# A change to a kernel

A Trainium2 kernel in raw Bass for eight cores. Each change is traced through the code before it is run; then its result is given, and at the end why.

## The inputs

From the reference program:

~~~python
D_MODEL = 1024
BATCH = 1
SEQ = 1024
DEPTH = 1
CHUNK = 64
LEFT_CHUNKS = 8
BAND = (LEFT_CHUNKS + 1) * CHUNK
REL_CLIP = 128
REL_TABLE = CHUNK + REL_CLIP
RWKV_HEAD_DIM = 64
RWKV_WIDTH = D_MODEL
RWKV_HEADS = RWKV_WIDTH // RWKV_HEAD_DIM
DECAY_LORA = 64
ICLR_LORA = 64
GATE_LORA = 160
RWKV_IN = 3 * RWKV_WIDTH + DECAY_LORA + ICLR_LORA + GATE_LORA
ATT_HEAD_DIM = 64
ATT_WIDTH = D_MODEL
ATT_HEADS = ATT_WIDTH // ATT_HEAD_DIM
IN_WIDTH = RWKV_IN + 3 * ATT_WIDTH + 2 * D_MODEL
MEM_TOKENS = 256
MEM_HEADS = 4
MEM_WIDTH = D_MODEL // 2
MEM_HEAD_DIM = MEM_WIDTH // MEM_HEADS
FFN_HIDDEN = ((8 * D_MODEL) // 3 + 255) // 256 * 256
NORM_EPS = 1e-6
GROUP_NORM_EPS = 64e-5
MASK_VALUE = -1e30
kernel_name = "hybrid_rwkv7_chunkattn_gated_block"
_drawn_inputs = setup_inputs
def setup_inputs(seed: int = 0) -> dict:
    key = jax.random.key(seed)
    ks = iter(jax.random.split(key, 48))
    def nrm(shape, scale):
        return jax.random.normal(next(ks), shape, jnp.float32) * scale
    def gain(width=D_MODEL):
        return 1.0 + nrm((DEPTH, width), 0.02)
    L = DEPTH
    return {
        "x": nrm((BATCH, SEQ, D_MODEL), 1.0),
        "mem": nrm((BATCH, MEM_TOKENS, D_MODEL), 1.0),
        "g_pre_mix": gain(),
        "g_post_mix": gain(),
        "w_in": nrm((L, D_MODEL, IN_WIDTH), D_MODEL ** -0.5),
        "shift_mix": jax.random.uniform(next(ks), (L, RWKV_IN), jnp.float32),
        "decay_base": jax.random.uniform(next(ks), (L, RWKV_WIDTH), jnp.float32, -6.0, -1.0),
        "decay_up": nrm((L, DECAY_LORA, RWKV_WIDTH), DECAY_LORA ** -0.5),
        "iclr_base": nrm((L, RWKV_WIDTH), 0.5),
        "iclr_up": nrm((L, ICLR_LORA, RWKV_WIDTH), ICLR_LORA ** -0.5),
        "gate_up": nrm((L, GATE_LORA, RWKV_WIDTH), GATE_LORA ** -0.5),
        "key_norm_scale": 0.85 + nrm((L, RWKV_WIDTH), 0.02),
        "key_iclr_scale": 1.0 + nrm((L, RWKV_WIDTH), 0.02),
        "bonus_scale": nrm((L, RWKV_HEADS, RWKV_HEAD_DIM), 0.1),
        "lnx_w": gain(RWKV_WIDTH),
        "lnx_b": nrm((L, RWKV_WIDTH), 0.02),
        "rel_bias": nrm((L, ATT_HEADS, REL_TABLE), 0.1),
        "w_branch_a": nrm((L, RWKV_WIDTH, D_MODEL), RWKV_WIDTH ** -0.5),
        "w_branch_b": nrm((L, ATT_WIDTH, D_MODEL), ATT_WIDTH ** -0.5),
        "w_out": nrm((L, D_MODEL, D_MODEL), D_MODEL ** -0.5),
        "g_pre_cross": gain(),
        "g_post_cross": gain(),
        "g_mem": gain(),
        "w_q_mem": nrm((L, D_MODEL, MEM_WIDTH), D_MODEL ** -0.5),
        "w_kv_mem": nrm((L, D_MODEL, 2 * MEM_WIDTH), D_MODEL ** -0.5),
        "w_o_mem": nrm((L, MEM_WIDTH, D_MODEL), MEM_WIDTH ** -0.5),
        "g_pre_ffn": gain(),
        "g_post_ffn": gain(),
        "w_ffn_in": nrm((L, D_MODEL, 2 * FFN_HIDDEN), D_MODEL ** -0.5),
        "w_ffn_out": nrm((L, FFN_HIDDEN, D_MODEL), FFN_HIDDEN ** -0.5),
    }
def setup_inputs(seed=0):
    import zlib
    import numpy as np
    out = dict(_drawn_inputs(seed))
    spreads = {}
    factors = {'g_post_mix': 3.771,
     'key_norm_scale': 3.572,
     'key_iclr_scale': 3.351,
     'lnx_w': 3.913,
     'lnx_b': 3.724,
     'rel_bias': 5.006,
     'g_pre_cross': 4.537,
     'g_post_cross': 12.656,
     'g_mem': 2.949,
     'g_pre_ffn': 3.923,
     'g_post_ffn': 26.455}
    for name, (base, spread) in spreads.items():
        noise = np.random.default_rng([zlib.crc32(name.encode()), seed]).standard_normal(out[name].shape)
        drawn = base * np.exp(spread * noise) if base else spread * noise
        out[name] = __import__('jax').numpy.asarray(drawn.astype(out[name].dtype))
    for name, factor in factors.items():
        out[name] = (out[name] * factor).astype(out[name].dtype)
    return out
~~~

## The kernel

This version passes the check below. Parts that the changes do not touch are left out, as marked.

~~~python
from contextlib import ExitStack
import numpy as np
import concourse.bass as bass
from concourse import mybir
F32 = mybir.dt.float32
F32R = mybir.dt.float32r
ALU = mybir.AluOpType
ACT = mybir.ActivationFunctionType
AX = mybir.AxisListType
P = 128
CORES = 8
D = 1024
# ... lines 13 to 16 left out
PAIRS = D // P
# ... lines 18 to 25 left out
BAND = BANDT * P
# ... lines 27 to 48 left out
C_BLK = C_RST + HALF
C_N = C_BLK + PER
(MIX_R, MIX_K, MIX_V, DEC_B, ICL_B, KNS, KIS, BON) = range(8)
PP = 8
Q_PRE = PAIRS * PP
Q_LORA = Q_PRE + KT
Q_MEM = Q_LORA + 3
Q_N = Q_MEM + KT
PAIR_BLOCKS = ("k", "v", "ak", "av", "r", "aq")
WHOLE_BLOCKS = ("r", "aq")
LORA_BLOCKS = 3
BLOCK_ORDER = [(name, i) for i in range(PAIRS) for name in PAIR_BLOCKS]
BLOCK_ORDER[1:1] = [("l0", 0)]
BLOCK_ORDER += [(f"{name}{h}", PAIRS) for name in ("mk", "mv") for h in range(MH)]
BLOCK_ORDER += [("l1", PAIRS), ("l2", PAIRS)]
BLOCKS = len(BLOCK_ORDER)
SPLIT_BLOCKS = [(name, i) for name, i in BLOCK_ORDER if name not in WHOLE_BLOCKS]
SPLIT_NAMES = {name for name, _ in SPLIT_BLOCKS}
RAWS, SPLITS = 2, 2
SQRT_SET, SIGMOID_SET, EXP_SET, SILU_SET = "sqrt_and_others", "sigmoid_and_others", "natural_log_exp_and_others", "silu_and_others"
SLOTS = 18
# ... lines 70 to 83 stand in the diff
PE_LAST.update({13: ["wb13", "wb14", "wb15"]})
PARTS = {"k": 8, "v": 8, "ak": 4, "av": 4, "ga": 8, "gb": 8, "wb": 16}
GATE_UNITS, GATE_RING, B_UNITS = 16, 4, 8
ONE, X_, T_, U_ = "1", "X", "T", "U"
PLACES = {f"seq{n}": ["0"] for n in range(1, 15)}
PLACES.update({name: [ONE] for name in ("out", "bon", "r", "aq", "l1", "l2", "mk1", "mk3", "mv1", "mv3", "mV0", "mV1")})
PLACES.update({name: [X_] for name in ("k", "pT0", "pT1", "own", "kk", "TB", "TK", "D32", "ownF", "KE", "H", "mT0", "ga", "wb")})
PLACES.update({name: [T_] for name in ("A", "B", "v", "TQ", "X32", "F", "ownQ", "mT1", "gb")})
PLACES.update({name: [U_] for name in ("avT", "TV", "up0", "up1", "ak", "Y", "ownK", "QE", "mk0", "mk2", "mv0", "mv2")})
PLACES.update({name: ["0", ONE] for name in ("av", "l0")})
PLACES["sc"] = [U_, "0", ONE]
LATE_SPLITS = [SPLIT_BLOCKS.index((name, PAIRS)) for name in ("mk0", "mk1")]
INVERSE_OPS = 2 * B32 + 1
ITERATIONS = PAIRS + 2
def product_of(name):
    product = name.rstrip("0123456789")
    if product in PARTS:
        return product, name == f"{product}0", name == f"{product}{PARTS[product] - 1}"
    if name == "yv":
        return "Y", True, False
    return name, name != "Y", True
def steps_at(i, slot):
    scan, after = 1 <= i <= PAIRS, i >= 2
    found = PE_SCAN.get(slot, []) + PE_ATT.get(slot, []) if scan else []
    if i < PAIRS:
        found = found + (PE_UP if i else PE_UP_FIRST).get(slot, [])
    if i == PAIRS:
        found = found + PE_MEMORY.get(slot, [])
# ... lines 112 to 124 stand in the diff
    for i in range(ITERATIONS):
        for slot in range(SLOTS):
            for name in steps_at(i, slot):
                product, _, last = product_of(name)
                if last:
                    for place in PLACES[product]:
                        at[place] = at.get(place, 0) + 1
                        counts[place, product, i] = at[place]
    return counts
class Env:
    def __init__(self, nc, ctx):
        self.nc, self.ctx = nc, ctx
    def sb(self, name, shape, dt=F32, ctx=None):
        return (ctx or self.ctx).enter_context(self.nc.sbuf_tensor(name, shape, dt))
    def sem(self, *names):
        found = [self.ctx.enter_context(self.nc.semaphore(n)) for n in names]
        return found if len(found) > 1 else found[0]
def hybrid_block(nc, a, out):
    with ExitStack() as ctx:
        e = Env(nc, ctx)
        e.d, e.out = a, out
# ... lines 146 to 174 left out
def norm_phase(e):
    nc, d = e.nc, e.d
    with ExitStack() as ctx:
        xb = e.sb("x_tok", [P, NT, D], ctx=ctx)
        junk = e.sb("squares", [P, D], ctx=ctx)
# ... lines 180 to 236 left out
            for g in range(2):
                for kt in range(KT):
                    vec.wait_ge(hi_made, g * KT + kt + 1)
                    nc.vector.scalar_tensor_tensor(out=e.lo[:, kt, cols(g)], in0=bank(kt), scalar=e.par[:, Q_PRE + kt:Q_PRE + kt + 1],
                                                   in1=e.hi[:, kt, cols(g)].bitcast(F32), op0=ALU.mult, op1=ALU.subtract).then_inc(lo_made, 1)
        @block.gpsimd
        def _(pool):
            for b in range(SPLITS):
                pool.wait_ge(e.w_high, b + 1)
                nc.gpsimd.tensor_tensor(e.w_lo[:, b], e.w_raw[:, b], e.w_hi[:, b].bitcast(F32), ALU.subtract).then_inc(e.w_low, 1)
        @block.tensor
        def _(pe):
            pe.wait_ge(e.const_in, 16)
            for g in range(2):
                pe.wait_ge(x_normed, 4 * g + 4)
                for kt in range(KT):
                    if g:
                        pe.wait_ge(lo_made, kt + 1)
                    for t in range(4):
# ... lines 256 to 269 stand in the diff
POOL_NEXT = {11: ["b"], 12: ["bt"], 13: ["kq"], 14: ["kp", "kt"], 15: ["rt"], 16: ["bias"]}
SKEW_AT = 3
def cleared_at(slot):
    done = sum(n for at, n in LEVELS_AT.items() if at < slot)
    return range(done, done + LEVELS_AT.get(slot, 0))
def mix_phase(e, mix):
    nc, d = e.nc, e.d
    sb = lambda name, shape, dt=F32: e.sb(name, shape, dt, mix)
    counts = count_products()
    raw, whi, wlo = e.w_raw, e.w_hi, e.w_lo
    lora, a = e.mem_k, e.mem_v
    lup = sb("lora_up", [P, P])
    om = sb("one_minus", [P, Q_N])
    kz, vz, L = (sb(n, [P, SEQ]) for n in ("k_cm", "v_cm", "decay"))
    dec, kk = e.sg[:, 0], e.sg[:, 1]
    kq, bt, kt_ = (sb(n, [P, SEQ]) for n in ("kq", "bt", "kt"))
    rz, rk = (e.sgate[:, n] for n in range(2))
    lam_own = sb("decay_own", [P, P])
    rt = sb("rt_own", [P, 2, P])
    lam = sb("chunk_decay", [P, 3, NC])
# ... lines 290 to 299 left out
    GT, H = (sb(n, [P, 2, NT, N]) for n in ("chunk_map", "chunk_add"))
    st = sb("state", [P, 2, N])
    kT, vT, mask = (sb(n, [P, BAND]) for n in ("att_k", "att_v", "att_mask"))
    pr, bias = (sb(n, [P, 2, BAND]) for n in ("probs", "bias"))
# ... lines 304 to 338 left out
    om_made, scaled, tanh_made, sg_made = e.sem("om_made", "scaled", "tanh_made", "sg_made")
    scanned, exps, sq_made, ln_made, root_made, am_made, products, dec_set = e.sem("scanned", "exps", "sq_made", "ln_made", "root_made", "am_made", "products", "dec_set")
    a_copied, start_in, inv, t_set, yv_mm = e.sem("a_copied", "inv_start_in", "inverse", "t_set", "yv_mm")
# ... lines 342 to 346 left out
    SCALED = [(name, i) for name, i in BLOCK_ORDER if name in ("l0", "l1", "l2", "k", "v", "r")]
# ... lines 348 to 363 left out
    def gate_unit(u):
        if u % GATE_RING < RAWS:
            return halves(raw[:, u % GATE_RING].rearrange("p k n -> p (k n)"))
        if u % GATE_RING == RAWS:
            return halves(kk)
        return halves(dec if u < GATE_RING else flat(bias[:]))
    def gate_unit_used(eng, u):
        name, n = ("ga", u) if u < PARTS["ga"] else ("gb", u - PARTS["ga"])
        if n == PARTS[name] - 1:
            product_done(eng, name, PAIRS)
        else:
            eng.wait_ge(g_used, u + 1 - (name == "gb"))
    b_homes = [vz[:], L[:], bt[:], kq[:], kt_[:], flat(bias[:]), flat(A_lane[:]), kz[:]]
# ... lines 377 to 382 left out
    def _(sp):
# ... lines 384 to 394 left out
        def load_b_unit(n):
            if n == 0:
                product_done(sp, "TK", PAIRS)
            elif n == B_UNITS - 2:
                sp.wait_ge(inv, INVERSE_OPS * PAIRS)
            elif n == B_UNITS - 1:
                product_done(sp, "mV1", PAIRS)
            sp.dma_start(halves(b_homes[n]), halves(d["mix_units"][GATE_UNITS + n])).then_inc(b_in[n], 16)
        for b in range(RAWS, BLOCKS):
            if BLOCK_ORDER[b] == ("mk0", PAIRS):
# ... lines 405 to 418 left out
        for n in range(B_UNITS):
            load_b_unit(n)
    @block.gpsimd
    def _(pool):
        tt = nc.gpsimd.tensor_tensor
        def split(n):
            if n < len(SPLIT_BLOCKS):
                pool.wait_ge(w_hi, n + 1)
                product_done(pool, *SPLIT_BLOCKS[n - SPLITS])
                tt(wlo[:, n % SPLITS], loaded(pool, *SPLIT_BLOCKS[n]), whi[:, n % SPLITS].bitcast(F32), ALU.subtract).then_inc(w_lo, 1)
        def split_after(name, i):
            n = split_of(name, i) + SPLITS
            if n not in LATE_SPLITS:
                split(n)
        def next_pair(name, i):
            if name == "bias":
                pool.wait_ge(bias_in, 16 * (i + 1))
                pool.wait_ge(mask_in, 16)
                tt(bias[:], bias[:], many(mask[:], 2), ALU.add).then_inc(bias_masked, 1)
            elif name == "b":
# ... lines 439 to 444 stand in the diff
            elif name == "bt":
                pool.wait_ge(products, made("b", i))
                pool.wait_ge(exps, 4 * i + 4)
                tt(bt[:], bt[:], L[:], ALU.mult).then_inc(products, 1)
            elif name == "kq":
                if i:
                    filled_with(pool, "TQ", i)
                tt(kq[:], kk, dec, ALU.mult).then_inc(products, 1)
            elif name == "kp":
                pool.wait_ge(am_made, i + 1)
                tt(kz[:], kz[:], a[:], ALU.mult).then_inc(products, 1)
            elif name == "kt":
                pool.wait_ge(products, made("kp", i))
                if i:
                    filled_with(pool, "TK", i)
                tt(kt_[:], kz[:], L[:], ALU.mult).then_inc(products, 1)
            elif name == "rt":
                taken_out(pool, "r", i)
                tt(rt[:, i % 2], rz, lam_own[:], ALU.mult).then_inc(products, 1)
        tt(e.h_own[:], e.hi[:, :, OWN - 1:].bitcast(F32), e.lo[:, :, OWN - 1:].bitcast(F32), ALU.add).then_inc(own_made, 1)
        for i in range(ITERATIONS):
            for slot in range(SLOTS):
                if i < PAIRS:
                    for name in POOL_NEXT.get(slot, ()):
                        next_pair(name, i)
                if (i, slot) == (PAIRS, 8):
                    for n in LATE_SPLITS:
# ... lines 472 to 479 stand in the diff
        def project(name, i, kts, spans):
            n = split_of(name, i)
            s = n % SPLITS
            places, banks = PLACES[name], banks_of(name)
            if kts[0] == 0:
                pe.wait_ge(w_lo, n + 1)
            for kt in kts:
                for b, cols in enumerate(spans):
                    to = banks[b][:, 0:cols.stop - cols.start]
                    mm(to, whi[:, s, kt], e.hi[:, kt, cols], start=kt == 0, stop=False)
                    mm(to, whi[:, s, kt], e.lo[:, kt, cols], start=False, stop=False)
                    last = mm(to, wlo[:, s, kt], e.hi[:, kt, cols], start=False, stop=kt == KT - 1)
                    if kt == KT - 1 and (len(places) > 1 or b == len(spans) - 1):
                        last.then_inc(filled[places[b] if len(places) > 1 else places[0]], 1)
        of_rows = [(c, j, h) for first in (0, 1) for c in range(NT) for j, h in ((0, first), (1, 1 - first))]
        of_quarters = [(c, j, h) for c in range(NT) for j in range(2) for h in range(2)]
        all_but_last = lambda order: [(c, j, h) for c, j, h in order if (c, h) != (NT - 1, 1)]
        crossed = ((0, 0), (1, 1), (0, 1), (1, 0))
        def step(name, i):
            product, first, _ = product_of(name)
            if first:
                for place in PLACES[product]:
                    if counts[place, product, i] > 1:
                        pe.wait_ge(emptied[place], counts[place, product, i] - 1)
            part = int(name[len(name.rstrip("0123456789")):] or 0)
            one = lambda n: mm(*n, start=True, stop=True, skip_group_check=True)
            banks = banks_of(product)
            done = filled[PLACES[product][0]]
            if product in ("ga", "gb"):
                u = part + (PARTS["ga"] if product == "gb" else 0)
# ... lines 510 to 514 left out
                last.then_inc(done if part == PARTS[product] - 1 else g_used, 1)
            elif product == "wb":
# ... lines 517 to 520 left out
                if part == PARTS[product] - 1:
                    last.then_inc(done, 1)
            elif product in PARTS:
                n = KT // PARTS[product]
                spans = {"k": hs, "v": hs}
                recent = [slice(SEQ - BAND, SEQ - BAND // 2), slice(SEQ - BAND // 2, SEQ)]
                project(product, i, range(n * part, n * part + n), spans.get(product, recent))
            elif name in ("r", "aq"):
# ... lines 529 to 536 left out
            elif name in ("l1", "l2"):
                project(name, i, range(KT), [slice(SEQ - RECENT, SEQ)])
            elif name in ("mT0", "mT1"):
# ... lines 540 to 544 left out
            elif name[:2] in ("mk", "mv"):
                taken_out(pe, "mT0", i)
                taken_out(pe, "mT1", i)
                project(name, i, range(KT), [mem_cols])
            elif name in ("mV0", "mV1"):
                taken_out(pe, "mv2", i)
                taken_out(pe, "mv3", i)
# ... lines 552 to 554 left out
            elif name in ("up0", "up1"):
# ... lines 556 to 560 left out
            elif name == "kk":
                pe.wait_ge(sq_made, i + 1)
                for h in range(2):
                    last = mm(banks[h], ones, kk[:, hs[h]], start=True, stop=True)
# ... lines 565 to 568 left out
            elif name == "avT":
                taken_out(pe, "av", i - 1)
# ... lines 571 to 573 left out
            elif name == "sc":
                taken_out(pe, "ak", i - 1)
                taken_out(pe, "aq", i - 1)
# ... lines 577 to 594 left out
            elif name in ("TV", "TB", "TQ", "TK"):
                src = {"TB": bt, "TK": kt_, "TQ": kq, "TV": vz}[name]
                if name == "TV":
# ... lines 598 to 603 left out
            elif name[:3] == "seq":
# ... lines 605 to 607 left out
                for j in range(2):
                    state = H[rows[j], 0, 0, :] if c == 1 else st[rows[j], c % 2, :]
                    last = one((banks[0][rows[j], 0:N], GT[rows[j], c % 2, c // 2, :], state))
                last.then_inc(done, 1)
            elif name == "yv":
# ... lines 613 to 618 left out
            elif name == "Y":
                pe.wait_ge(yv_mm, i - 1)
                taken_out(pe, "ownQ", i - 1)
                taken_out(pe, f"seq{NC - 2}", i)
# ... lines 623 to 625 left out
            elif name == "A":
# ... lines 627 to 644 left out
            elif name == "X32":
                taken_out(pe, "A", i)
                pe.wait_ge(t_set, 2 * i)
# ... lines 648 to 651 left out
            elif name == "D32":
# ... lines 653 to 658 left out
            elif name == "F":
                taken_out(pe, "D32", i)
                taken_out(pe, "TB", i)
# ... lines 662 to 664 left out
            elif name == "ownF":
# ... lines 666 to 669 left out
            elif name == "KE":
                taken_out(pe, "F", i)
# ... lines 672 to 676 left out
            elif name == "ownK":
                taken_out(pe, "ownF", i)
# ... lines 679 to 682 left out
            elif name == "ownQ":
                taken_out(pe, "ownF", i)
                taken_out(pe, "TQ", i)
# ... lines 686 to 689 left out
            elif name == "QE":
                taken_out(pe, "F", i)
                taken_out(pe, "TQ", i)
# ... lines 693 to 695 left out
            elif name == "H":
                taken_out(pe, "KE", i)
                taken_out(pe, "TV", i)
# ... lines 699 to 703 left out
        for i in range(ITERATIONS):
            for slot in range(SLOTS):
                for name in steps_at(i, slot):
                    step(name, i)
    @block.scalar
    def _(act):
        go = nc.scalar.activation
        def load_bias(i):
            act.wait_ge(e.bias_out, 16 * (i + 1))
            act.dma_start(bias[:], e.bias_d[2 * i:2 * i + 2].rearrange("h p c -> p h c")).then_inc(bias_in, 16)
        def split(n):
# ... lines 715 to 717 left out
        def split_after(name, i):
            n = split_of(name, i) + SPLITS
            if n not in LATE_SPLITS:
                split(n)
# ... lines 722 to 727 left out
        def last_pair(name, i):
            part = int(name[-1]) if name[-1].isdigit() else 0
            if name in ("exp0", "exp1"):
                act.wait_ge(top_made, i)
                go(pr[:, part], pr[:, part], ACT.Exp, bias=less_top[:, part:part + 1], accum_out=sums[:, part:part + 1]).then_inc(probs_made, 1)
# ... lines 733 to 747 left out
        def scan(name, i):
            place = PLACES[name][0]
            filled_with(act, name, i)
            if name == "A":
                for q in range(BLK):
                    part = slice(q * B32, (q + 1) * B32)
                    at_ = q % PER * B32
                    go(A32[part], by_chunk(two_of(name)[part])[:, :, at_:at_ + B32], ACT.Copy).then_inc(a_copied, 1)
            elif name in ("TV", "TB", "TQ", "TK"):
                dst = {"TB": Bm, "TK": Km, "TQ": Qm, "TV": Vm}[name]
                if name == "TV":
                    go(tile(e.v_own, i - 1), tile(two_of(name), NT - 1), ACT.Copy).then_inc(v_kept, 1)
                go(wide(dst), two_of(name), ACT.Copy).then_inc(emptied[place], 1)
            elif name == "D32":
                for odd in odd_rows:
                    done = go(T[odd, :, 0:B32], by_chunk(two_of(name)[odd])[:, :, 0:B32], ACT.Copy)
                done.then_inc(emptied[place], 1)
            elif name == "F":
                go(wide(FA), two_of(name), ACT.Copy).then_inc(emptied[place], 1)
            elif name == "ownF":
                go(FO[:], by_bank(two_of(name))[:, :, 0:C], ACT.Copy).then_inc(emptied[place], 1)
            elif name == "Y":
                go(by_bank(tile(e.y_tok, i - 2)), by_bank(two_of(name))[:, :, 0:N], ACT.Copy).then_inc(emptied[place], 1)
        def next_pair(name, i):
            if name == "bias":
# ... lines 773 to 777 left out
            elif name == "l0":
# ... lines 779 to 781 left out
                done.then_inc(scaled, 1)
                split_after(name, i)
                taken_out(act, name, i)
                go(lora[0:N, :], lora[0:N, :], ACT.Tanh).then_inc(tanh_made, 1)
            elif name in ("up0", "up1"):
# ... lines 787 to 792 left out
                go(L[:, hs[part]], banks_of(name)[0], ACT.Sigmoid, bias=param(i, DEC_B))
                go(a[:, hs[part]], banks_of(name)[1], ACT.Sigmoid, bias=param(i, ICL_B)).then_inc(emptied[U_], 1)
                if part and i + 1 < PAIRS:
                    load_lora_up(i + 1)
            elif name in ("k", "v"):
                filled_with(act, name, i)
                act.wait_ge(om_made, 1)
                if i:
                    if name == "k":
                        act.wait_ge(products, made("rk", i - 1))
                    else:
                        filled_with(act, "TV", i)
                for h in range(2):
                    done = go((kz if name == "k" else vz)[:, hs[h]], banks_of(name)[h], ACT.Copy, scale=less(i, MIX_K if name == "k" else MIX_V))
                done.then_inc(scaled, 1)
                split_after(name, i)
            elif name == "r":
                filled_with(act, name, i)
                go(rz, one_of(name)[:, 1:P + 1], ACT.Copy, scale=less(i, MIX_R)).then_inc(scaled, 1)
            elif name in ("ak", "av"):
                filled_with(act, name, i)
                for h in range(2):
                    done = go((kT if name == "ak" else vT)[:, h * BAND // 2:(h + 1) * BAND // 2], banks_of(name)[h][:, 0:BAND // 2], ACT.Copy)
                    if name == "av":
# ... lines 817 to 823 stand in the diff
            elif name == "exps":
                act.wait_ge(scanned, 2 * i + 2)
                if i == 0:
                    act.wait_ge(dec_set, 1)
                nc.scalar.preload_act_table_set(EXP_SET)
                L3, dec3 = by_chunk(L[:]), by_chunk(dec)
                go(lam[:, i % 3, :], L3[:, :, C - 1], ACT.Exp, scale=-EXP_HALF).then_inc(exps, 1)
                go(dec3[:, :, 1:], L3[:, :, 0:C - 1], ACT.Exp, scale=-EXP_HALF).then_inc(exps, 1)
                go(lam_own[:], L[:, OWN:], ACT.Exp, scale=-EXP_HALF).then_inc(exps, 1)
                act.wait_ge(exps, 4 * i + 3)
                go(L[:], L[:], ACT.Exp, scale=EXP_HALF).then_inc(exps, 1)
            elif name == "sq":
                taken_out(act, "k", i)
                go(kk, kz[:], ACT.Square, scale=param(i, KNS)).then_inc(sq_made, 1)
            elif name == "root":
                taken_out(act, "kk", i)
                go(kk, kk, ACT.Ln).then_inc(ln_made, 1)
                act.wait_ge(ln_made, i + 1)
                go(kk, kk, ACT.Exp, scale=-0.5).then_inc(root_made, 1)
            elif name == "am":
                act.wait_ge(products, made("b", i))
                go(a[:], a[:], ACT.Identity, scale=param(i, KIS), bias=less(i, KIS)).then_inc(am_made, 1)
        def memory(name, i):
            part = int(name[-1]) if name[-1].isdigit() else 0
            if name == "load":
# ... lines 849 to 851 left out
            elif name == "squares":
# ... lines 853 to 857 left out
            elif name == "root_of_mean":
# ... lines 859 to 861 left out
            elif name == "splits":
                for n in LATE_SPLITS:
                    split(n)
            elif name == "scaled":
# ... lines 866 to 868 left out
            elif name in ("mT0", "mT1"):
# ... lines 870 to 874 left out
            elif name in ("ga", "gb"):
                if name == "ga":
                    nc.scalar.preload_act_table_set(SIGMOID_SET)
                    act.wait_ge(products, made("rt", PAIRS - 1))
                filled_with(act, name, i)
                go(e.sg[:, ("ga", "gb").index(name)], two_of(name), ACT.Sigmoid).then_inc(emptied[PLACES[name][0]], 1)
            elif name in ("l1", "l2"):
                filled_with(act, name, i)
                go(e.sgate[:, part - 1], one_of(name)[:, P:2 * P], ACT.Copy, scale=om[:, Q_LORA + part:Q_LORA + part + 1]).then_inc(scaled, 1)
                taken_out(act, name, i)
                go(e.sgate[:, part - 1], e.sgate[:, part - 1], ACT.Sigmoid).then_inc(sg_made, 1)
            else:
                filled_with(act, name, i)
                n = HALF if name[:2] == "mV" else MEM
                dst = {"mk": e.mem_k, "mv": kz, "mV": e.mem_v}[name[:2]]
                go(dst[:, part * n:(part + 1) * n], one_of(name)[:, 0:n], ACT.Copy).then_inc(emptied[PLACES[name][0]], 1)
                if name[:2] != "mV":
                    split_after(name, i)
        nc.scalar.preload_act_table_set(SIGMOID_SET)
        load_lora_up(0)
# ... lines 895 to 905 stand in the diff
                    for name in ACT_ATT.get(slot, ()):
                        last_pair(name, i)
                if i < PAIRS:
                    for name in (ACT_NEXT if i else ACT_FIRST).get(slot, ()):
                        next_pair(name, i)
                if i == PAIRS:
                    for name in ACT_MEMORY.get(slot, ()):
                        memory(name, i)
    @block.vector
    def _(vec):
        tt, ts, stt = nc.vector.tensor_tensor, nc.vector.tensor_scalar, nc.vector.scalar_tensor_tensor
        def shift(dst, mix_, name, i):
            src = two_of(name)
            vec.wait_ge(scaled, scaled_to(name, i))
            upper = stt(out=dst[:, HALF:], in0=src[:, HALF - 1:SEQ - 1], scalar=mix_, in1=dst[:, HALF:], op0=ALU.mult, op1=ALU.add)
            if name == "l0":
                upper.then_inc(emptied[ONE], 1)
            stt(out=dst[:, 1:HALF], in0=src[:, 0:HALF - 1], scalar=mix_, in1=dst[:, 1:HALF], op0=ALU.mult, op1=ALU.add).then_inc(emptied[PLACES[name][0]], 1)
        def shift_own(dst, mix_, name, i):
            vec.wait_ge(scaled, scaled_to(name, i))
            first = 0 if name == "r" else P - 1
            stt(out=dst, in0=one_of(name)[:, first:first + P], scalar=mix_, in1=dst, op0=ALU.mult, op1=ALU.add).then_inc(emptied[ONE], 1)
        def state(name, i):
            c = int(name[3:])
            filled_with(vec, name, i)
            stt(out=st[:, (c + 1) % 2, :], in0=one_of(name)[:, 0:N], scalar=lam[:, (i - 2) % 3, c:c + 1], in1=H[:, c % 2, c // 2, :],
                op0=ALU.mult, op1=ALU.add).then_inc(emptied["0"], 1)
        def last_pair(name, i):
            if name == "sc":
                vec.wait_ge(bias_masked, i)
                filled_with(vec, name, i)
                for j, place in ((0, U_), (1, "0")):
                    b = BANKS_OF[place][0]
                    nc.vector.tensor_tensor_reduce(out=pr[:, j], in0=e.psum[:, b * HALF:b * HALF + BAND], in1=bias[:, j], scale=1.0, scalar=-3e38, op0=ALU.add, op1=ALU.max,
# ... lines 940 to 948 left out
        def next_pair(name, i):
            if name == "shift k":
                shift(kz, param(i, MIX_K), "k", i)
            elif name == "shift v":
                shift(vz, param(i, MIX_V), "v", i)
            elif name == "l0":
                shift(lora, e.par[:, Q_LORA:Q_LORA + 1], name, i)
            elif name == "r":
                shift_own(rz, param(i, MIX_R), name, i)
            elif name in ("scan0", "scan1"):
                n = int(name[4])
                taken_out(vec, f"up{n}", i)
                nc.vector.tensor_tensor_scan(L[:, hs[n]], e.consts[:, C_RST:C_RST + HALF], L[:, hs[n]], 0.0, ALU.mult, ALU.add).then_inc(scanned, 1)
            elif name == "kk":
                filled_with(vec, name, i)
                for h in range(2):
                    done = ts(kk[:, hs[h]], banks_of(name)[h], 1e-24, None, ALU.max)
                done.then_inc(emptied[X_], 1)
            elif name == "kk normed":
                vec.wait_ge(root_made, i + 1)
                stt(out=kk, in0=kz[:], scalar=param(i, KNS), in1=kk, op0=ALU.mult, op1=ALU.mult).then_inc(products, 1)
        def memory(name, i):
# ... lines 971 to 977 left out
            elif name in ("mT0", "mT1"):
# ... lines 979 to 984 left out
            elif name in ("l1", "l2"):
                shift_own(e.sgate[:, part - 1], e.par[:, Q_LORA + part:Q_LORA + part + 1], name, i)
        def levels(i, slot):
            n = INVERSE_OPS * (i - 1)
            if slot == 2:
                vec.wait_ge(start_in, 16 * i)
            for s in cleared_at(slot):
# ... lines 992 to 998 left out
        def scan(name, i):
# ... lines 1000 to 1002 left out
                stt(out=rk, in0=rz, scalar=param(i - 1, BON), in1=kz[:, OWN:], op0=ALU.mult, op1=ALU.mult).then_inc(products, 1)
            elif name == "A":
                vec.wait_ge(a_copied, BLK * i)
                nc.vector.tensor_copy(AT[:], by_chunk(two_of(name))[:, :, B32:C]).then_inc(emptied[T_], 1)
                by_lane = A32[:].rearrange("p n (j x) -> p j x n", x=1).broadcast_to([P, B32, 2, NB])
                nc.vector.transpose(A_lane[:].rearrange("p j i -> p i j"), by_lane).then_inc(inv, 1)
            elif name == "B":
                filled_with(vec, name, i)
                tt(Bs[:], by_chunk(two_of(name)), many(const(C_LOW, C), NB), ALU.mult).then_inc(emptied[T_], 1)
            elif name == "own":
                filled_with(vec, name, i)
                upto = const(C_UPEQ, C).rearrange("p (j a t) -> p j a t", j=1, a=1).broadcast_to([P, 2, 2, C])
                src = two_of(name).rearrange("p (j a t) -> p j a t", j=2, t=C)[:, :, 0:2]
                tt(own[:], src, upto, ALU.mult).then_inc(emptied[X_], 1)
            elif name == "blocks":
                if i > 1:
                    vec.wait_ge(t_set, 2 * (i - 1))
                vec.wait_ge(inv, n + INVERSE_OPS - 2)
                nc.vector.transpose(T32[:].rearrange("p (c m) -> p c m", m=B32), T_lane[:].rearrange("p i c -> p c i")).then_inc(inv, 1)
                vec.wait_ge(inv, n + INVERSE_OPS - 1)
# ... lines 1023 to 1028 stand in the diff
                ts(X32[:], by_chunk(two_of(name))[:, :, 0:B32], -1.0, None, ALU.mult).then_inc(emptied[T_], 1)
            elif name == "KE":
                filled_with(vec, name, i)
                taken_out(vec, "TK", i)
                tt(by_head(Km), by_head(Km), two_of(name).rearrange("p (j c k) -> p j c k", j=2, k=N), ALU.subtract).then_inc(emptied[X_], 1)
            elif name == "ownK":
                filled_with(vec, name, i)
                tt(Kr[:], own[:, :, 1], by_bank(two_of(name))[:, :, 0:C], ALU.subtract).then_inc(emptied[U_], 1)
            elif name == "ownQ":
                filled_with(vec, name, i)
                tt(Gr[:], by_bank(rt[:, (i - 1) % 2]), by_bank(two_of(name))[:, :, 0:C], ALU.subtract).then_inc(emptied[T_], 1)
            elif name == "QE":
                filled_with(vec, name, i)
                tt(GT[:].rearrange("p h c k -> p (h c) k"), many(const(C_EYE, N), NB), by_chunk(two_of(name)), ALU.subtract).then_inc(emptied[U_], 1)
            elif name == "H":
                filled_with(vec, name, i)
                scale = lam[:, (i - 1) % 3].rearrange("p (c h k) -> p h c k", h=2, k=1).broadcast_to([P, 2, NT, N])
                tt(H[:], two_of(name).rearrange("p (h c k) -> p h c k", h=2, k=N), scale, ALU.mult).then_inc(emptied[X_], 1)
        ts(om[:], e.par[:], -1.0, 1.0, ALU.mult, ALU.add).then_inc(om_made, 1)
        nc.vector.memset(by_chunk(dec)[:, :, 0], 1.0).then_inc(dec_set, 1)
        vec.wait_ge(om_made, 1)
        for i in range(ITERATIONS):
            for slot in range(SLOTS):
                states = [name for name in steps_at(i, slot) if name[:3] == "seq"]
                of_scan = VEC_SCAN.get(slot, ()) if 1 <= i <= PAIRS else ()
                of_next = (VEC_NEXT if i else VEC_FIRST).get(slot, ()) if i < PAIRS else ()
# ... lines 1055 to 1066 stand in the diff
                for name in of_scan:
                    scan(name, i)
                if 1 <= i <= PAIRS:
                    for name in VEC_ATT.get(slot, ()):
                        last_pair(name, i)
                for name in of_next:
                    next_pair(name, i)
                if i == PAIRS:
                    for name in VEC_MEMORY.get(slot, ()):
                        memory(name, i)
                if 1 <= i <= PAIRS:
                    levels(i, slot)
UNITS = [("wa", 8), ("wo", 8), ("cq", 4), ("co", 4)]
UNITS += [(f"f{n}{s}", 4) for n in range(FFN // FN) for s in "gu"] + [("fd", FFT)]
FIRST = {name: sum(k for _, k in UNITS[:n]) for n, (name, _) in enumerate(UNITS)}
LAST = {name: FIRST[name] + k for name, k in UNITS}
N_UNITS = sum(k for _, k in UNITS)
FFN_UNITS = (FIRST["f0g"], FIRST["fd"])
RING, SPLIT_RING = 9, 4
WHOLE = ("co",)
SPLIT_UNITS = [u for name, k in UNITS if name not in WHOLE for u in range(FIRST[name], FIRST[name] + k)]
WHOLE_UNITS = [u for name, k in UNITS if name in WHOLE for u in range(FIRST[name], FIRST[name] + k)]
def splits_after():
    after = {}
    for k, u in enumerate(SPLIT_UNITS):
        if k >= SPLIT_RING:
            used = max([SPLIT_UNITS[k - SPLIT_RING]] + [w for w in WHOLE_UNITS if w <= u - RING])
            after.setdefault(used, []).append(k)
    return after
SPLITS_AFTER = splits_after()
(ROW_LNW, ROW_LNB, ROW_POST_MIX, ROW_PRE_CROSS, ROW_POST_CROSS, ROW_PRE_FFN, ROW_POST_FFN) = range(7)
GAIN_ROWS, ROW_PLACES = 7, 5
NORM_ROWS = [n % ROW_PLACES for n in (ROW_POST_MIX, ROW_PRE_CROSS, ROW_POST_CROSS, ROW_PRE_FFN, ROW_POST_FFN)]
GN_STEPS = ["sum", "mean", "center", "square", "var", "ms", "rs", "scale", "gain", "add"]
def tail_phase(e):
    nc, d = e.nc, e.d
    with ExitStack() as ctx:
# ... lines 1104 to 1248 left out
        def _(act):
# ... lines 1250 to 1253 left out
            def split(k):
# ... lines 1255 to 1259 left out
            def used(name):
                for u in range(FIRST[name], LAST[name]):
                    for k in SPLITS_AFTER.get(u, ()):
                        split(k)
# ... lines 1264 to 1268 left out
            def root(n):
# ... lines 1270 to 1280 left out
            for k in range(SPLIT_RING):
                split(k)
# ... lines 1283 to 1293 left out
            root(0)
            act.wait_ge(x_made, 1)
            squares_of(1, x[:])
            root(1)
# ... lines 1298 to 1305 left out
            for h in range(MH):
                go(pr[:, h], span(6, D)[:, h * MEM:(h + 1) * MEM], ACT.Exp, bias=sm[:, 1, h:h + 1], accum_out=sm[:, 2, h:h + 1]).then_inc(s_exp, 1)
# ... lines 1308 to 1315 left out
            root(2)
            act.wait_ge(x_made, 2)
            squares_of(3, x[:])
            root(3)
# ... lines 1320 to 1337 left out
            root(4)
        @block.vector
        def _(vec):
            tt, ts, stt = nc.vector.tensor_tensor, nc.vector.tensor_scalar, nc.vector.scalar_tensor_tensor
            def split(k):
# ... lines 1343 to 1346 left out
            def used(name, n=None):
                for u in range(FIRST[name], LAST[name]) if n is None else [FIRST[name] + n]:
                    for k in SPLITS_AFTER.get(u, ()):
                        split(k)
# ... lines 1351 to 1366 left out
            def normed(n):
# ... lines 1368 to 1400 left out
            for k in range(SPLIT_RING):
                split(k)
# ... lines 1403 to 1420 left out
            normed(1)
# ... lines 1422 to 1435 left out
            normed(3)
# ... lines 1437 to 1487 left out
def lay_out(i):
# ... lines 1489 to 1493 left out
    aq, ak, av = (blocks_of(cols(base + n * D, D)) for n in range(3))
    lora = np.zeros((D, LORA_BLOCKS * P), win.dtype)
    lora[:, 0:288] = cols(3 * D, 288)
    by_name = {"k": k, "r": r, "v": v, "ak": ak, "av": av, "aq": aq}
# ... lines 1498 to 1536 left out
~~~

## The check

Each version is built for the chip and then run in the instruction-level simulator with its race detector on. The run must end, and the outputs must be finite and agree with the reference within bounds. A version can fail by a data race, a semaphore race, a deadlock, NaN or inf, wrong values, a read of memory that it has not written, or a refusal by the build. The simulator fills memory that was never written with NaN and refuses most reads of bytes that still belong to an earlier tile.

## Change 1, to the kernel above

~~~diff
--- before.py
+++ after.py
@@ -70,14 +70,14 @@
 PE_SCAN = {0: ["A"], 2: ["B"], 4: ["TV"], 7: ["own"], 9: ["TB"], 10: ["TQ"], 11: ["TK"], 12: ["X32"], 13: ["D32"], 14: ["F", "ownF"], 15: ["KE", "ownK", "ownQ"], 16: ["QE", "H"]}
 PE_ATT = {1: ["sc"], 3: ["avT"], 5: ["pT0"], 6: ["pT1"], 7: ["out"], 8: ["bon"]}
 PE_STATE = {2 + n: [f"seq{n + 1}"] for n in range(10)}
-PE_STATE.update({12: ["seq11", "seq12"], 13: ["yv", "seq13", "seq14"]})
+PE_STATE.update({12: ["seq11", "seq12"], 13: ["seq13"], 14: ["yv", "seq14"], 15: ["Y"]})
 PE_NEXT = {n: [f"k{2 * n}", f"k{2 * n + 1}"] for n in range(4)}
 PE_NEXT.update({4 + n: [f"v{2 * n}", f"v{2 * n + 1}"] for n in range(4)})
 PE_NEXT.update({8 + n: [f"ak{n}"] for n in range(4)})
 PE_NEXT.update({12: ["r"], 13: ["aq"]})
 PE_NEXT.update({14 + n: [f"av{n}"] for n in range(4)})
 PE_UP, PE_UP_FIRST = {5: ["up0"], 6: ["up1"], 8: ["kk"]}, {4: ["l0"], 6: ["up0"], 7: ["up1"], 8: ["kk"]}
-PE_MEMORY = {8: ["mT0", "mT1"], 10: ["mk0", "mk1"], 11: ["mk2", "mk3"], 12: ["mv0", "mv1"], 14: ["mv2", "mv3"], 15: ["mV0"], 16: ["mV1"], 17: ["l1", "l2"]}
+PE_MEMORY = {8: ["mT0", "mT1"], 10: ["mk0", "mk1"], 11: ["mk2", "mk3"], 12: ["mv0", "mv1"], 13: ["mv2", "mv3"], 15: ["mV0"], 16: ["mV1"], 17: ["l1", "l2"]}
 PE_GATES = {n: [f"ga{2 * n}", f"ga{2 * n + 1}"] for n in range(4)}
 PE_GATES.update({4 + n: [f"gb{2 * n}", f"gb{2 * n + 1}"] for n in range(4)})
 PE_LAST = {n: [f"wb{n}"] for n in range(14)}
@@ -112,13 +112,11 @@
     state = PE_STATE.get(slot, []) if after else []
     filler = (PE_NEXT if i < PAIRS else PE_GATES if i == PAIRS else PE_LAST).get(slot, [])
     if slot == 12:
-        return state[:1] + filler + state[1:] + found
+        return state[:1] + filler + found + state[1:]
     if slot == 13:
-        return state[:2] + filler + found + state[2:]
-    if slot == 14:
-        return filler + (["Y"] if after else []) + found
-    if slot > 14:
-        return filler + found
+        return filler + found + state
+    if slot > 13:
+        return filler + state + found
     return state + found + filler
 def count_products():
     at, counts = {}, {}
@@ -256,14 +254,14 @@
                         last = nc.tensor.transpose(bank(kt)[:, t * P:(t + 1) * P], xb[:, 4 * g + t, kt * P:(kt + 1) * P], e.ident)
                     last.then_inc(transposed, 1)
 PRODUCTS = ["kk", "b", "bt", "kq", "kp", "kt", "rt", "rk"]
-ACT_SCAN = {0: ["A"], 4: ["TV"], 9: ["TB"], 10: ["TQ"], 11: ["TK"], 14: ["F", "ownF"]}
+ACT_SCAN = {0: ["A"], 4: ["TV"], 9: ["TB"], 10: ["TQ"], 11: ["TK"], 14: ["D32", "F", "ownF"]}
 ACT_ATT = {1: ["exp0", "exp1"], 2: ["scale0", "scale1"], 3: ["avT"], 5: ["pT0"], 6: ["pT1"], 7: ["out"], 8: ["bon"]}
-ACT_NEXT = {3: ["k"], 4: ["bias"], 5: ["up0"], 6: ["up1", "sq"], 7: ["v"], 8: ["exps"], 9: ["root"], 11: ["ak"], 12: ["start", "r"], 13: ["am", "aq"], 17: ["av"]}
+ACT_NEXT = {3: ["k"], 4: ["bias"], 5: ["up0"], 6: ["up1", "sq"], 7: ["v"], 8: ["exps"], 9: ["root"], 11: ["ak"], 12: ["start", "r"], 13: ["aq"], 14: ["am", "split"], 17: ["av"]}
 ACT_FIRST = {**ACT_NEXT, 4: ["l0"], 5: [], 6: ["up0", "sq"], 7: ["up1", "v"], 8: [], 9: ["exps", "root"]}
-ACT_MEMORY = {0: ["load"], 2: ["squares"], 3: ["root_of_mean"], 4: ["ga"], 5: ["scaled"], 8: ["gb", "mT0", "mT1", "splits"], 10: ["mk0", "mk1"], 11: ["mk2", "mk3"], 12: ["mv0", "mv1"], 14: ["mv2", "mv3"], 15: ["mV0"], 16: ["mV1"], 17: ["l1", "l2"]}
+ACT_MEMORY = {0: ["load"], 2: ["squares"], 3: ["root_of_mean"], 4: ["ga"], 5: ["scaled"], 8: ["gb", "mT0", "mT1", "splits"], 10: ["mk0", "mk1"], 11: ["mk2", "mk3"], 12: ["mv0", "mv1"], 13: ["mv2", "mv3"], 15: ["mV0"], 16: ["mV1"], 17: ["l1", "l2"]}
 VEC_SCAN = {0: ["rk"], 1: ["A"], 2: ["B"], 7: ["own"], 11: ["blocks"], 12: ["X32"], 15: ["KE", "ownK", "ownQ"], 16: ["QE", "H"]}
 VEC_ATT = {1: ["sc"], 3: ["sums"]}
-VEC_NEXT = {4: ["shift k"], 6: ["scan0"], 7: ["scan1"], 8: ["shift v", "kk"], 10: ["kk normed"], 12: ["r"]}
+VEC_NEXT = {4: ["shift k"], 6: ["scan0"], 7: ["scan1"], 8: ["shift v", "kk"], 12: ["r"]}
 VEC_FIRST = {**VEC_NEXT, 4: ["l0", "shift k"], 6: [], 7: ["scan0"], 8: ["scan1", "shift v", "kk"]}
 VEC_MEMORY = {3: ["mean"], 4: ["factor"], 8: ["mT0", "mT1"], 17: ["l1", "l2"]}
 LEVELS_AT = {2: 3, 3: 4, 4: 4, 5: 3, 6: 4, 7: 4, 8: 1, 9: 4, 10: 4}
@@ -439,6 +437,7 @@
                 pool.wait_ge(products, made("kk", i))
                 taken_out(pool, "up1", i)
                 if i:
+                    pool.wait_ge(t_set, 2 * i)
                     filled_with(pool, "TB", i)
                     filled_with(pool, "own", i)
                 tt(bt[:], kk, a[:], ALU.mult).then_inc(products, 1)
@@ -472,8 +471,10 @@
                         split(n)
                 for name in steps_at(i, slot):
                     product, _, last = product_of(name)
-                    if last and product in SPLIT_NAMES:
+                    if last and product in SPLIT_NAMES and product != "ak":
                         split_after(product, i)
+                if slot == 15 and i < PAIRS:
+                    split_after("ak", i)
     @block.tensor
     def _(pe):
         mm, tr = nc.tensor.matmul, nc.tensor.transpose
@@ -817,7 +818,10 @@
                         done.then_inc(emptied[PLACES[name][h]], 1)
                 if name == "ak":
                     done.then_inc(emptied[U_], 1)
-                split_after(name, i)
+                else:
+                    split_after(name, i)
+            elif name == "split":
+                split_after("ak", i)
             elif name == "aq":
                 filled_with(act, name, i)
                 go(qT[:], one_of(name)[:, 1:P + 1], ACT.Copy, scale=float(N) ** -0.5).then_inc(emptied[ONE], 1)
@@ -895,11 +899,8 @@
         load_bias(0)
         for i in range(ITERATIONS):
             for slot in range(SLOTS):
-                if slot == 14:
-                    if 1 <= i <= PAIRS:
-                        scan("D32", i)
-                    if i >= 2:
-                        scan("Y", i)
+                if slot == 15 and i >= 2:
+                    scan("Y", i)
                 if 1 <= i <= PAIRS:
                     for name in ACT_SCAN.get(slot, ()):
                         scan(name, i)
@@ -1023,6 +1024,7 @@
                 filled_with(vec, "out", i)
                 for j in range(2):
                     on_diagonals(nc.vector, j).then_inc(t_set, 1)
+            elif name == "transposed":
                 nc.vector.transpose(TT32[:].rearrange("p (n i) -> p n i", i=B32), T32[:].rearrange("p (j n) -> p n j", n=NB)).then_inc(inv, 1)
             elif name == "X32":
                 filled_with(vec, name, i)
@@ -1055,12 +1057,16 @@
                 if slot == 12:
                     for name in states[:1]:
                         state(name, i)
+                    if of_scan:
+                        scan("transposed", i)
                     for name in of_next:
                         next_pair(name, i)
+                    for name in of_scan:
+                        scan(name, i)
                     for name in states[1:]:
                         state(name, i)
-                    for name in of_scan:
-                        scan(name, i)
+                    if i < PAIRS:
+                        next_pair("kk normed", i)
                     continue
                 for name in states:
                     state(name, i)
~~~

### Trace

1. The diff, in order.
 - `PE_STATE`: seq11, seq12 in slot 12, seq13 in slot 13, yv and seq14 in slot 14, Y in slot 15. Places "0" and U.
 - `PE_MEMORY`: mv2, mv3 from slot 14 to 13. Place U.
 - `steps_at`: new mix in slots 12, 13 and above 13, for TensorE and every user of the counts.
 - `ACT_SCAN`, `ACT_NEXT`, `ACT_MEMORY`: D32 joins the table, am goes to 14, "split" is new, mv2 and mv3 go to 13.
 - `VEC_NEXT`: "kk normed" leaves slot 10.
 - GpSimd "b": a new wait on `t_set`. The split after ak goes to slot 15.
 - ScalarE: the split after ak is separated from ak. D32 and Y lose their hard-coded slot 14, and Y runs at the head of slot 15.
 - VectorE: "transposed" is its own step (TT32, `inv`). Slot 12 is reordered, with kk normed at its end.

2. Slot 12 on TensorE in a middle trip, i = 3: `state[:1] + filler + found + state[1:]` gives seq11, r, X32, seq12. VectorE gives seq11, transposed, r, X32, seq12, kk normed. Each VectorE item waits on a TensorE item in the same relative order. Product r is in place ONE and X32 in T, so seq12's wait concerns only place "0", last used by seq11. VectorE empties seq11 first, so nothing waits backwards here.

3. Does splitting off "transposed" lose a wait? The printed part of "blocks" waits for `inv` at `n + INVERSE_OPS - 1` after the T32 transpose, and "transposed" is issued later on the same VectorE queue. That wait still stands ahead of its read of T32. Its increment is the last of the iteration's `inv` increments, with no other `inv` increment in the printed lines between. The count holds.

4. Can kk normed at the end of VectorE slot 12 block something needed for X32? GpSimd's b waits for `products` from kk normed, and ScalarE's am waits for b, now in slot 14. For VectorE to reach kk normed, X32 must be filled by TensorE slot 12, which needs r. ScalarE's r itself waits only for TensorE's r. ScalarE's am comes after D32, F and ownF, all ahead of it in its slot 14. GpSimd's `pool.wait_ge(t_set, 2 * i)` is met by the two on_diagonals increments in VectorE slot 11 of the same i, before kk normed. No cycle is printed among these.

5. The late split after ak: `SPLITS` is 2, and split blocks run k, v, ak, av, so the split after ak serves the next k. TensorE first needs it at k0 of the next trip, slot 0. ScalarE does it in slot 14 and GpSimd in slot 15, before that. The current av was split after v. This closes for i = 0 to 7, with the raw-load lines left out.

6. Place U: yv (slot 14) opens product Y and Y (slot 15) closes it. `product_of("yv")` gives `"Y", True, False`, so yv carries the `emptied` wait and Y the count. Between them TensorE issues seq14, F, ownF and av1, of places "0", X, T and "0"/ONE. ownK in slot 15 comes after Y in `filler + state + found`, so it counts Y before itself, and ScalarE takes Y out at the start of its slot 15. Place U holds.

7. Place "0" in slot 14. It is used by `seq{n}`, by `av` (`["0", ONE]`), by l0 and by sc. `PE_NEXT.update({14 + n: [f"av{n}"] for n in range(4)})` starts av0 in slot 14 and ends with av3 in slot 17. For i = 2 `steps_at` now returns in slot 14 `filler + state + found` = av0, yv, seq14, F, ownF. The old order put seq14 at the end of slot 13, ahead of av0. Is av0 still allowed to start?

8. The counts for "0" by hand, where only the last part of a product counts:
 - i = 0: l0 is 1 and av is 2.
 - i = 1: sc is 3 and av is 4.
 - i = 2: sc is 5, seq1 to seq10 (slots 2 to 11) are 6 to 15, seq11 is 16, seq12 is 17, seq13 is 18, seq14 (slot 14) is 19, av (at av3, slot 17) is 20.

 So `counts["0", "av", 2]` is 20.

9. The step for av0: `product_of("av0")` gives first true. The loop runs `pe.wait_ge(emptied[place], counts[place, product, i] - 1)`, which for "0" is `emptied["0"] >= 19`. The nineteenth increment is seq14's, from VectorE's `state`: `filled_with(vec, name, i)`, then `.then_inc(emptied["0"], 1)`.

10. Could `emptied["0"]` reach 19 without seq14? VectorE issues in order and waits for seq14 to be filled. That fill comes only from `last.then_inc(done, 1)` in TensorE's seq step, which stands behind av0 on TensorE's queue. The other releases of "0" are one per product: l0, sc, each seq and av. The av release of this trip needs av itself. The value stops at 18. The Trainium skill's TensorE page says matmuls start and complete in program order, and only a weight load can be pulled ahead. Seq14's matmul therefore cannot pass the blocked wait.

11. Does this occur on every schedule? It needs `i >= 2` for the state and `i < PAIRS` for the filler. D = 1024 and P = 128 give PAIRS = 8, so trips 2 to 7 have it. Trips 0 and 1 have no seq steps. At i = 8 the gates end in slot 7. The first trip that has it is i = 2, and no timing changes it.

12. The remaining place, mv2 and mv3 in slot 13 at i = PAIRS: TensorE gives mv2, mv3, D32, seq13. ScalarE takes mv2 and mv3 in its slot 13, ahead of its D32. Both follow mv0 and mv1 on U in the same order, so no second fault shows.

13. Weighing: the reordering of VectorE, GpSimd and ScalarE closes on its printed waits. The certain fault is in `steps_at`: in trip 2 TensorE waits at av0 for `emptied["0"]` to reach 19, while seq14, which alone can bring it there, stands behind it. Trips 0 and 1 show no earlier fault in the printed lines. The forecast is that TensorE and VectorE wait on each other for ever at slot 14 of i = 2.

Verdict before the run: it deadlocks (chance of passing: 3 in 100).

### Result

The version deadlocked.

~~~text
DeadlockException: Deadlock detected!
simulate(): machine quiescent with 10 timeline(s) still parked — deadlock:
  Core 0: ACT waits for PE, PE waits for ACT.
  Core 0: ACT is stuck at I-7210 (Activation, kernel.py:767): placeT_filled (Sem132) is 13 and must be >= 14. PE I-2257 (Matmult, kernel.py:506) would add 1, but comes 51 instructions after I-2200, where PE is stuck; 44 more instructions would add to it.
  Core 0: PE is stuck at I-2200 (EventSemaphore, just before kernel.py:490): place0_emptied (Sem134) is 18 and must be >= 19. ACT I-7222 (Activation, kernel.py:816) would add 1, but comes 7 instructions after I-7210, where ACT is stuck; 110 more instructions would add to it.
  Core 0: PL is stuck at I-567 (TensorTensor, kernel.py:454): am_made (Sem168) is 2 and must be >= 3. ACT I-7214 (Activation, kernel.py:849) would add 1, but comes 2 instructions after I-7210, where ACT is stuck; 5 more instructions would add to it.
  Core 0: DVE is stuck at I-8290 (TensorScalarPtr, kernel.py:932): place0_filled (Sem129) is 18 and must be >= 19. PE I-2224 (Matmult, kernel.py:506) would add 1, but comes 20 instructions after I-2200, where PE is stuck; 110 more instruc
~~~

## Trying a fix

Steps 9 and 10 found this: PE I-2200 is av0's wait, `place0_emptied` 18 against 19, and DVE's missing fill, 18 against 19, is seq14's. ACT's T count, 13 against 14, is F behind them. The cut message needs only seq14 moved before av0.

~~~diff
--- before.py
+++ after.py
@@ -116,5 +116,7 @@
     if slot == 13:
         return filler + found + state
-    if slot > 13:
+    if slot == 14:
+        return state + filler + found
+    if slot > 14:
         return filler + state + found
     return state + found + filler
~~~

Slot 14 of trip 2 becomes yv, seq14, av0, F, ownF. Seq14 waits only for seq13, so VectorE can bring `emptied["0"]` to 19 before av0 needs more. The counts keep their values, and Y still follows yv on place U in slot 15. The risk is a second fault hidden behind the first, such as a buffer reused too early by the moved kk normed, am or split, or a left-out wait of yv. The printed waits give none, so passing is likely. Chance of passing: 84 in 100.

The patched version passed the check.

The run confirms that moving seq14 ahead of av0 ends the deadlock and that no second fault was hidden in this check; the patched version was not run on a chip. It cures the fault. It gives up av0 as filler between seq13 and seq14; seq14 stays in slot 14. Seq14 at the end of slot 13 in `PE_STATE` would also come before av0 (not run). "Seq14 waits only for seq13" guesses at left-out lines 605 to 607.

## Why change 1 failed

The rule comes from the code: a product's first part waits for `counts - 1` releases of its place, while the count is taken at its last part. Every product counted earlier on that place must therefore be issued before that first part. Until change 1, seq14 closed slot 13, ahead of the first part of `av`.

A chip would hang too: the wait is real, and the Trainium skill's TensorE page pulls only weight loads ahead (not run).

The trace in hindsight. The forecast was right. Steps 7 to 10 decided it and hold, and `am_made` 2 of 3 fits trip 2 from step 11.

Step 1 is false in giving mv2 and mv3 "Place U.", and step 12 in "Both follow mv0 and mv1 on U": `PLACES` puts mv1 and mv3 in ONE, only mv0 and mv2 in U.

Step 12 also has "TensorE gives mv2, mv3, D32, seq13"; `found` starts with the scan entries, so the order is D32, mv2, mv3, seq13.

Step 6 swaps two places: `PLACES` puts F in T and ownF in X. Neither is U, so its conclusion is unaffected.

Step 2 is false in "Each VectorE item waits on a TensorE item": transposed has no wait of its own in the printed lines, r waits for ScalarE's `scaled`, and kk normed waits for ScalarE's `root_made`.

Step 5 is false for i = 7 in "the split after ak serves the next k": it would be mk0, which is in `LATE_SPLITS` and skipped. i = 0 to 6 hold.

Step 5 noted left-out load lines; step 2 did not note that seq's own waits are partly left out. The deadlock left the later trips untested. The patched version ran them all and passed, so the reordering of the other engines, which it keeps, met no fault in the simulator.

To carry over. When a schedule table moves a product that shares a counted place with a multi-part product, check on the issuing engine that it does not fall between that product's first and last parts, because the count is taken at the last part while the wait stands at the first.
